# A change to a kernel

A Trainium2 kernel in Tile. Each change is traced through the code before it is run; then its result is given, and at the end why.

## The inputs

From the reference program:

~~~python
D_MODEL = 1024
BATCH = 1
SEQ = 1024
DEPTH = 1
D_MIX = D_MODEL
GROUP_W = D_MIX // 4
GRID_W = 64
NA_HEADS = 8
NA_HEAD_DIM = GROUP_W // NA_HEADS
NA_ROWS = 8
NA_COLS = 16
CONV_WIDTH = 31
POOL_WINDOWS = (2, 4, 8, 16)
POOL_GROUPS = len(POOL_WINDOWS)
POOL_GROUP_W = GROUP_W // POOL_GROUPS
SGU_HEADS = 4
SGU_HEAD_DIM = GROUP_W // SGU_HEADS
SGU_CHUNK = 128
D_IN = 8 * GROUP_W + D_MIX
RMS_EPS = 1e-6
LN_EPS = 1e-5
kernel_name = "hybrid_parallel_na_conv_pool_sgu_encoder"
_first_inputs = setup_inputs
_narrow_inputs = setup_inputs
~~~

The reference program's inputs, by name, type and shape:

~~~text
x: float32 [1, 1024, 1024]
norm_g: float32 [1, 1024]
w_in: float32 [1, 1024, 3072]
na_rpb: float32 [1, 8, 15, 31]
conv_dw_w: float32 [1, 31, 256]
conv_dw_b: float32 [1, 256]
conv_ln_g: float32 [1, 256]
conv_ln_b: float32 [1, 256]
conv_pw: float32 [1, 256, 256]
pool_w: float32 [1, 4, 64, 64]
pool_scale: float32 [1, 256]
sgu_ln_g: float32 [1, 256]
sgu_ln_b: float32 [1, 256]
sgu_w: float32 [1, 4, 128, 128]
sgu_b: float32 [1, 4, 128]
w_out: float32 [1, 1024, 1024]
final_g: float32 [1024]
~~~

## The kernel

This version passes the check below.

~~~python
import numpy as np
from contextlib import ExitStack
import concourse.bass as bass
import concourse.tile as tile
from concourse import mybir
from concourse._compat import with_exitstack
F32 = mybir.dt.float32
F32R = mybir.dt.float32r
AF = mybir.ActivationFunctionType
ALU = mybir.AluOpType
AX = mybir.AxisListType
PSUM = bass.MemoryType.PSUM
P = 128
D = 1024
S = 1024
KO = D // P
TT = S // P
GW = 256
HEADS = 8
DH = 32
GRID = 64
ROWS = 16
KH = 8
KW = 16
NR = KH + 4
CONV = 31
HALF = CONV // 2
WINDOWS = (2, 4, 8, 16)
RMS_EPS = 1e-6
LN_EPS = 1e-5
NEG = -2.0 ** 100
PAD = 32
SW = S + 2 * PAD
NSLOT = 10
RAW = 6
NP = (0, 1, 2, 3)
ATT0, ATT1, CONV0, CONV1 = 10, 38, 4, 28
T_Q, T_K, T_V, T_GA, T_GB, T_PO, T_U, T_SV, T_G = 0, 2, 4, 6, 8, 10, 12, 14, 16
def view(ap, dims):
    return bass.AP(tensor=ap.tensor, offset=ap.offset, ap=[list(ap.ap[0])] + dims)
@with_exitstack
def encoder_kernel(ctx: ExitStack, tc: tile.TileContext, a: dict, out: bass.AP):
    nc = tc.nc
    v, s, g, pe, ld = nc.vector, nc.scalar, nc.gpsimd, nc.tensor, nc.sync
    const = ctx.enter_context(tc.tile_pool(name="const", bufs=1))
    slots = ctx.enter_context(tc.tile_pool(name="slots", bufs=NSLOT))
    wpool = ctx.enter_context(tc.tile_pool(name="wpool", bufs=2))
    dram = ctx.enter_context(tc.tile_pool(name="dram", bufs=1, space=bass.MemoryType.DRAM))
    h_ctx, start_ctx = ExitStack(), ExitStack()
    hpool = h_ctx.enter_context(tc.tile_pool(name="hpool", bufs=1))
    psz = ctx.enter_context(tc.tile_pool(name="psz", bufs=2, space=PSUM))
    pss = ctx.enter_context(tc.tile_pool(name="pss", bufs=1, space=PSUM))
    pso = ctx.enter_context(tc.tile_pool(name="pso", bufs=1, space=PSUM))
    psv = ctx.enter_context(tc.tile_pool(name="psv", bufs=1, space=PSUM))
    psb = ctx.enter_context(tc.tile_pool(name="psb", bufs=1, space=PSUM))
    st = start_ctx.enter_context(tc.tile_pool(name="start", bufs=1))
    stx = start_ctx.enter_context(tc.tile_pool(name="startx", bufs=2))
    def slot(nm, dt=F32):
        return slots.tile([P, SW], dt, name=nm, tag="S")
    def vbank():
        return psv.tile([P, 512], F32, name="pv")
    def zbank():
        return psz.tile([P, 512], F32, name="z_ps", tag="z")
    def bbank():
        return psb.tile([P, 512], F32, name="b_ps", tag="b")
    x_t, xT_t = {}, {}
    bt = const.tile([P, HEADS, 2, NR, KW], F32, name="bt")
    pk = const.tile([P, 1670], F32, name="pk")
    def load_x(t):
        if t < 3:
            x_t[t] = bt.rearrange("p h a r i -> p (h a r i)")[:, t * D:(t + 1) * D]
        elif t == 6:
            x_t[t] = pk[:, 0:D]
        elif t in (4, 5):
            x_t[t] = wpool.tile([P, KO, P], F32, name="wraw").rearrange("p k c -> p (k c)")
        else:
            x_t[t] = st.tile([P, D], F32, name="x_sb", bufs=2)
        ld.dma_start(out=x_t[t], in_=a["x"][t * P:(t + 1) * P, :])
    def load_xT(t, part=0, parts=1):
        if part == 0:
            xT_t[t] = slot("xT_sb")[:, 0:D].rearrange("p (k t) -> p k t", k=KO)
        n = KO // parts
        ks = slice(part * n, part * n + n)
        ld.dma_start(out=xT_t[t][:, ks], in_=a["xT"][t][:, ks])
    wtm = []
    def load_w(n, parts=1):
        raw = (slot("wtm")[:, 0:1024] if n < 2 else st.tile([P, 1024], F32, name="wtm_raw", bufs=2)).rearrange(
            "p (k c) -> p k c", k=2)
        step = 2 // parts
        for k in range(0, 2, step):
            ld.dma_start(out=raw[:, k:k + step], in_=a["w_tm"][n][:, k:k + step])
        wtm.append((raw, st.tile([P, 2, 512], F32R, name=f"wtm_hi{n}"), st.tile([P, 2, 512], F32R, name=f"wtm_lo{n}")))
    pk_bt = st.tile([P, 284], F32, name="pk_bt")
    ohe = pk_bt[:, 0:188].rearrange("p (r x) -> p r x", r=4)
    rpb = pk_bt[:, 188:284]
    pk_early = const.tile([P, 136], F32, name="pk_early")
    g_sb, ident = pk_early[:, 0:KO], pk_early[:, KO:KO + P]
    ld.dma_start(out=pk_early, in_=a["pk_early"])
    load_xT(0, 0, 2)
    load_w(0, 2)
    load_xT(0, 1, 2)
    ld.dma_start(out=pk_bt, in_=a["pk_bt"])
    load_xT(1)
    for n in range(1, 4):
        load_w(n)
    load_xT(2)
    load_xT(3)
    load_x(0)
    load_x(4)
    load_xT(4)
    load_x(1)
    load_x(5)
    load_xT(5)
    load_x(2)
    load_x(3)
    load_xT(6)
    load_x(6)
    load_xT(7)
    load_x(7)
    ones = const.tile([P, P], F32, name="ones")
    v.memset(ones, 1.0)
    warm = const.tile([P, 1], F32, name="warm")
    s.activation(out=warm, in_=ones[:, 0:1], func=AF.Sqrt)
    mean_w = const.tile([P, P], F32, name="mean_w")
    v.memset(mean_w, 1.0 / GW)
    cvec = pk[:, 0:12].rearrange("p (n c) -> p n c", n=6)
    dw = pk[:, 12:76].rearrange("p (c k) -> p c k", c=2)
    icnt = pk[:, 76:110].rearrange("p (c k) -> p c k", c=2)
    rowm = pk[:, 110:134].rearrange("p (a r) -> p a r", a=2)
    pw = pk[:, 134:646].rearrange("p (c k) -> p c k", c=2)
    ws = pk[:, 646:1158].rearrange("p (h k) -> p h k", h=4)
    bsb = pk[:, 1158:1414].rearrange("p (c k) -> p c k", c=2)
    poolw = pk[:, 1414:1670].rearrange("p (c k) -> p c k", c=2)
    hhi = hpool.tile([P, KO, S], F32R, name="hhi")
    hlo = hpool.tile([P, KO, S], F32R, name="hlo")
    ss = st.tile([P, TT], F32, name="ss")
    rstd = st.tile([P, TT], F32, name="rstd")
    va_d = dram.tile([SW, GW], F32, name="va_d")
    zpad = st.tile([2 * PAD, GW], F32, name="zpad")
    v.memset(zpad, 0.0)
    def bias_part(i4, ps):
        for j in range(4):
            i = 4 * i4 + j
            oh = st.tile([P, P], F32, name="oh", bufs=4)
            v.tensor_copy(out=oh.rearrange("p (k r c) -> p k r c", k=4, r=4),
                          in_=view(ohe[:, 0, 15 - i:23 - i], [[8, 4], [47, 4], [1, 8]]))
            pe.matmul(ps[:, j * 96:(j + 1) * 96], lhsT=oh, rhs=rpb,
                      start=True, stop=True)
    def bias_out(i4, ps):
        for m in range(2):
            s.activation(out=bt[:, :, m, :, 4 * i4:4 * i4 + 4],
                         in_=ps[:, 0:384].rearrange("p (j h r) -> p h r j", j=4, h=HEADS), func=AF.Copy)
    def h_raw(t, ks, e):
        xT = xT_t[t]
        ts = slice(t * P, (t + 1) * P)
        e.tensor_tensor(out=xT[:, ks], in0=xT[:, ks],
                        in1=g_sb[:, ks].unsqueeze(2).broadcast_to([P, ks.stop - ks.start, P]), op=ALU.mult)
        s.activation(out=hhi[:, ks, ts], in_=xT[:, ks], func=AF.Copy)
        v.tensor_tensor(out=hlo[:, ks, ts], in0=xT[:, ks], in1=hhi[:, ks, ts], op=ALU.subtract)
    def h_rstd(t):
        xs = x_t[t]
        s.activation(out=xs, in_=xs, func=AF.Square, accum_out=ss[:, t:t + 1])
        v.tensor_scalar(out=rstd[:, t:t + 1], in0=ss[:, t:t + 1], scalar1=1.0 / D, scalar2=RMS_EPS,
                        op0=ALU.mult, op1=ALU.add)
        s.activation(out=rstd[:, t:t + 1], in_=rstd[:, t:t + 1], func=AF.Sqrt)
        v.reciprocal(out=rstd[:, t:t + 1], in_=rstd[:, t:t + 1])
    def h_gain(t):
        g.tensor_tensor(out=xT_t[t], in0=xT_t[t], in1=g_sb.unsqueeze(2).broadcast_to([P, KO, P]), op=ALU.mult)
    def h_norm(t):
        xT = xT_t[t]
        ts = slice(t * P, (t + 1) * P)
        diag = stx.tile([P, P], F32, name="diag")
        v.tensor_scalar(out=diag, in0=ident, scalar1=rstd[:, t:t + 1], scalar2=None, op0=ALU.mult)
        rb = rbank(t)
        pe.matmul(rb, lhsT=ones, rhs=diag, start=True, stop=True)
        v.tensor_tensor(out=xT, in0=xT, in1=rb.unsqueeze(1).broadcast_to([P, KO, P]), op=ALU.mult)
        s.activation(out=hhi[:, :, ts], in_=xT, func=AF.Copy)
        (g if t in NP else v).tensor_tensor(out=hlo[:, :, ts], in0=xT, in1=hhi[:, :, ts], op=ALU.subtract)
    def tm_mm(t, z, c):
        ts = slice(t * P, (t + 1) * P)
        _, hi, lo = wtm[c]
        for n, (ha, wa) in enumerate(((hhi, hi), (hlo, hi), (hhi, lo))):
            for k in range(2):
                pe.matmul(z, lhsT=ha[:, 2 * c + k, ts], rhs=wa[:, k, :], start=(c == 0 and n == 0 and k == 0),
                          stop=(c == 3 and n == 2 and k == 1))
    va_t, vn, vnv = {}, [], []
    def tm_out(t, z):
        if not vn:
            vn.extend(slot("vn") for _ in range(2))
            vnv.extend(w[:, 0:1024].rearrange("p (n c) -> p n c", c=P) for w in vn)
        sc = rstd[:, t:t + 1] if t < RAW else 1.0
        va = stx.tile([P, GW], F32, name="va")
        s.activation(out=va, in_=z[:, 0:GW], func=AF.Copy, scale=sc)
        for c in range(2):
            zc = z[:, GW + c * P:GW + (c + 1) * P]
            if t < RAW:
                v.tensor_scalar(out=vnv[c][:, t, :], in0=zc, scalar1=sc, scalar2=None, op0=ALU.mult)
            else:
                v.tensor_copy(out=vnv[c][:, t, :], in_=zc)
        for r in range(2):
            row = PAD + t // 2 * 256 + (2 * (t % 2) + r) * 8
            dst = va_d[row:row + 8, :]
            ld.dma_start(out=bass.AP(tensor=dst.tensor, offset=dst.offset, ap=[[32 * GW, 8], [GW, 8], [1, GW]]),
                        in_=va[64 * r:64 * r + 64, :])
    z0, z1 = zbank(), zbank()
    r_sa = pss.tile([P, 2, 256], F32, name="sa", tag="sa").rearrange("p h x -> p (h x)")
    b_sb = pss.tile([P, 2, 512], F32, name="sb", tag="sb")
    banks = [b_sb[:, 0], b_sb[:, 1], pso.tile([P, 512], F32, name="ac"), bbank()]
    rbanks = [r_sa, None]
    def rbank(t):
        n, j = divmod((t - RAW) % TT, 4)
        if rbanks[n] is None:
            rbanks[n] = bbank()
        return rbanks[n][:, j * P:(j + 1) * P]
    for _ in range(10):
        pe.matmul(r_sa[:, 0:P], lhsT=ones, rhs=ones, start=True, stop=True)
    for c in range(4):
        raw, hi, lo = wtm[c]
        ks = slice(2 * c, 2 * c + 2)
        h_raw(0, ks, v)
        if c == 0:
            for k in range(2):
                s.activation(out=hi[:, k], in_=raw[:, k], func=AF.Copy)
        else:
            s.activation(out=hi, in_=raw, func=AF.Copy)
        v.tensor_tensor(out=lo[:, 0], in0=raw[:, 0], in1=hi[:, 0], op=ALU.subtract)
        g.tensor_tensor(out=lo[:, 1], in0=raw[:, 1], in1=hi[:, 1], op=ALU.subtract)
        h_raw(1, ks, v)
        tm_mm(0, z0, c)
        tm_mm(1, z1, c)
        bias_part(c, banks[c])
    h_raw(2, slice(0, KO), g)
    h_rstd(0)
    h_raw(3, slice(0, KO), g)
    h_rstd(1)
    tm_out(0, z0)
    tm_out(1, z1)
    for t in range(2, TT):
        z = vbank() if t % 3 == 2 else zbank()
        for c in range(4):
            tm_mm(t, z, c)
        if t < RAW:
            h_rstd(t)
        if t == 2:
            for c in range(4):
                bias_out(c, banks[c])
        if 2 <= t and t + 2 < TT:
            if t + 2 < RAW:
                h_raw(t + 2, slice(0, KO), g)
            else:
                h_gain(t + 2)
                h_rstd(t + 2)
                h_norm(t + 2)
        if t - 2 < RAW:
            h_norm(t - 2)
        tm_out(t, z)
        if t == 6:
            ld.dma_start(out=pk, in_=a["pk"])
            ld.dma_start(out=bass.AP(tensor=va_d.tensor, offset=va_d.offset,
                                     ap=[[(PAD + S) * GW, 2], [GW, PAD], [1, GW]]), in_=zpad)
    for t in range(TT - 2, RAW):
        h_norm(t)
    stat = st.tile([P, TT, 2], F32, name="stat")
    for c in range(2):
        s.activation(out=vn[c][:, 0:S], in_=vn[c][:, 0:S], func=AF.Gelu_apprx_tanh)
    for t in range(TT):
        bn = stx.tile([P, 2, 6], F32, name="bn")
        for c in range(2):
            v.bn_stats(out=bn[:, c, :], in_=vnv[c][:, t, :])
        v.bn_aggr(out=stat[:, t, :], in_=bn)
    srs = st.tile([P, TT], F32, name="srs")
    v.tensor_scalar(out=srs, in0=stat[:, :, 1], scalar1=LN_EPS, scalar2=None, op0=ALU.add)
    s.activation(out=srs, in_=srs, func=AF.Sqrt)
    v.reciprocal(out=srs, in_=srs)
    for c in range(2):
        for t in range(TT):
            v.tensor_scalar(out=vnv[c][:, t, :], in0=vnv[c][:, t, :], scalar1=stat[:, t, 0:1], scalar2=srs[:, t:t + 1],
                            op0=ALU.subtract, op1=ALU.mult)
    rs = st.tile([P, 4 * P], F32, name="rs")
    g.partition_all_reduce(rs, ws.rearrange("p h k -> p (h k)"), P, bass.bass_isa.ReduceOp.add)
    for c in range(2):
        for hh in range(2):
            hs = slice(64 * hh, 64 * hh + 64)
            v.scalar_tensor_tensor(out=bsb[hs, c, :], in0=rs[hs, (2 * c + hh) * P:(2 * c + hh + 1) * P],
                                   scalar=cvec[hs, 5, c:c + 1], in1=bsb[hs, c, :], op0=ALU.mult, op1=ALU.add)
    for m, rows in ((0, range(9, 12)), (1, range(4))):
        for r in rows:
            v.tensor_scalar(out=bt[:, :, m, r, :], in0=bt[:, :, m, r, :], scalar1=rowm[:, m, r:r + 1], scalar2=None,
                            op0=ALU.add)
    v.tensor_scalar(out=dw, in0=dw, scalar1=0.5, scalar2=None, op0=ALU.mult)
    dw2 = dw.rearrange("p c (j e) -> p c j e", e=2)
    dws = const.tile([P, 2, 16], F32, name="dws")
    v.tensor_tensor(out=dws, in0=dw2[:, :, :, 0], in1=dw2[:, :, :, 1], op=ALU.add)
    start_ctx.close()
    att_ctx = ExitStack()
    at = att_ctx.enter_context(tc.tile_pool(name="att", bufs=2, reuse_waits="tile"))
    hc, cc, qkt, ya = [slot("ch")], [], [], []
    qkt.append([slot(n, F32R) for n in ("qhi", "qlo", "khi", "klo")])
    cc.append(slot("cc"))
    hc.append(slot("ch"))
    ya.append(slot("ya"))
    qkt.append([slot(n, F32R) for n in ("qhi", "qlo", "khi", "klo")])
    cc.append(slot("cc"))
    ut = [slot("u") for _ in range(2)]
    ya.append(slot("ya"))
    pt = [[slot(n) for n in ("px", "pa", "pb")] for _ in range(2)]
    yr = {kt: slot("yr") for kt in (6, 7, 4, 5)}
    sq = [slot("sq") for _ in range(2)]
    yb = [slot("yb") for _ in range(2)]
    wts = {}
    def prep(ct):
        raw = wpool.tile([P, KO, P], F32, name="wraw")
        ld.dma_start(out=raw, in_=a["w_in"][ct])
        wts[ct] = []
        for q in range(2):
            hi = wpool.tile([P, 4, P], F32R, name="whi", bufs=3)
            lo = wpool.tile([P, 4, P], F32R, name="wlo", bufs=3)
            s.activation(out=hi, in_=raw[:, 4 * q:4 * q + 4], func=AF.Copy)
            g.tensor_tensor(out=lo, in0=raw[:, 4 * q:4 * q + 4], in1=hi, op=ALU.subtract)
            wts[ct].append((hi, lo))
    def gemm_bank(ct, b):
        z = zbank()
        n = 0
        for q in range(2):
            hi, lo = wts[ct][q]
            for wa, ha in ((hi, hhi), (lo, hhi), (hi, hlo)):
                for k in range(4):
                    pe.matmul(z, lhsT=wa[:, k, :], rhs=ha[:, 4 * q + k, b * 512:(b + 1) * 512],
                              start=(n == 0), stop=(n == 3 * KO - 1))
                    n += 1
        return z
    q_d = dram.tile([2, 2, DH, 4, 4, 256], F32, name="q_d")
    k_d = dram.tile([2, 2, DH, 4, SW], F32, name="k_d")
    o_d = dram.tile([2, 4, 4, 256], F32, name="o_d")
    r_d = dram.tile([2, 4, S], F32, name="r_d")
    def evac_q(hg):
        hi, lo = qkt[hg][0:2]
        def f(b, z):
            zv = z.rearrange("p (r b i) -> p b r i", r=8, b=4)
            hv, lv = (t[:, 0:S].rearrange("p (b r i) -> p b r i", b=4, r=16)[:, :, 8 * b:8 * b + 8] for t in (hi, lo))
            s.activation(out=hv, in_=zv, func=AF.Copy)
            v.tensor_tensor(out=lv, in0=zv, in1=hv, op=ALU.subtract)
            if b == 1:
                for n, src in enumerate((hi, lo)):
                    for bb in range(4):
                        ld.dma_start(out=q_d[hg, n, :, bb].rearrange("d h x -> h d x"),
                                     in_=src[:, bb * 256:(bb + 1) * 256].bitcast(F32))
        return f
    def evac_k(hg):
        hi, lo = qkt[hg][2:4]
        def f(b, z):
            if b == 0:
                for t in (hi, lo):
                    v.memset(t[:, 0:PAD].bitcast(F32), 0.0)
                    v.memset(t[:, PAD + S:SW].bitcast(F32), 0.0)
            for k in range(2):
                o = PAD + (2 * b + k) * 256
                zv = z[:, k * 256:(k + 1) * 256].rearrange("p (r x c) -> p x r c", r=4, x=8)
                hv, lv = (t[:, o:o + 256].rearrange("p (x r c) -> p x r c", r=4, x=8) for t in (hi, lo))
                s.activation(out=hv, in_=zv, func=AF.Copy)
                v.tensor_tensor(out=lv, in0=zv, in1=hv, op=ALU.subtract)
            if b == 1:
                for n, src in enumerate((hi, lo)):
                    ld.dma_start(out=k_d[hg, n].rearrange("d h x -> h d x"), in_=src.bitcast(F32))
        return f
    qm_d = dram.tile([P, S], F32, name="qm_d")
    kc_d = dram.tile([32, SW], F32, name="kc_d")
    for dst, name, rows, n in ((qm_d, "qmask", P, S), (kc_d, "kcol", 32, SW)):
        raw = at.tile([P, 1280], F32, name="T", bufs=3)[0:rows, 0:n]
        rnd = at.tile([P, 1280], F32R, name="T", bufs=3)[0:rows, 0:n]
        ld.dma_start(out=raw, in_=a[name])
        s.activation(out=rnd, in_=raw, func=AF.Copy)
        ld.dma_start(out=dst, in_=rnd.bitcast(F32))
    groups = [(hg, b) for hg in range(2) for b in range(4)]
    kst, vk, qst, pts = {}, {}, {}, {}
    def att_loads(gi):
        hg, b = groups[gi]
        vk[gi] = at.tile([P, 4, P], F32, name="vk")
        src = va_d[64 * b:64 * b + P, hg * P:(hg + 1) * P]
        ld.dma_start(out=vk[gi], in_=bass.AP(tensor=src.tensor, offset=src.offset,
                                             ap=[[GW, P], [256 * GW, 4], [1, P]]))
        qst[gi] = at.tile([P, 4, 256], F32R, name="qst")
        for n in range(2):
            src = q_d[hg, n, :, b]
            ld.dma_start(out=qst[gi][64 * n:64 + 32 * n].bitcast(F32),
                         in_=bass.AP(tensor=src.tensor, offset=src.offset, ap=[[0, 2 - n], [4096, DH], [1, 1024]]))
        ld.dma_start(out=qst[gi][96:128].rearrange("p h x -> p (h x)").bitcast(F32), in_=qm_d[32 * b:32 * b + 32])
    def att_keys(hg, h):
        kst[hg, h] = at.tile([P, SW], F32R, name="kst", bufs=4)
        ld.dma_start(out=kst[hg, h][0:64].bitcast(F32), in_=k_d[hg, :, :, h].rearrange("l d x -> (l d) x"))
        ld.dma_start(out=kst[hg, h][64:96].bitcast(F32), in_=k_d[hg, 0, :, h])
        ld.dma_start(out=kst[hg, h][96:128].bitcast(F32), in_=kc_d)
    def att_scores(j):
        gi, hp = j // 2, j % 2
        hg, b = groups[gi]
        if b == 0:
            for h in (2 * hp, 2 * hp + 1):
                att_keys(hg, h)
        if hp == 0 and gi not in qst:
            att_loads(gi)
        if hp == 1 and gi + 1 < len(groups) and groups[gi + 1][0] == hg:
            att_loads(gi + 1)
        h0 = 4 * hg + 2 * hp
        mf = bt[:, h0:h0 + 2].rearrange("p h a r i -> p h (a r i)")
        sa = pss.tile([P, 2, 256], F32, name="sa", tag="sa")
        sb = pss.tile([P, 2, 512], F32, name="sb", tag="sb")
        for i in range(2):
            h = 2 * hp + i
            kk, qq = kst[hg, h], qst[gi]
            def keys(kt):
                o = kt * 256 + 64 * b
                return kk[:, o:o + P]
            def qs(r0, r1):
                return qq[:, h, r0 * KW:r1 * KW]
            pe.matmul(sa[:, i, 0:128], lhsT=keys(0), rhs=qs(0, 8), start=True, stop=True)
            pe.matmul(sa[:, i, 128:256], lhsT=keys(3), rhs=qs(8, 16), start=True, stop=True)
            pe.matmul(sb[:, i, 0:192], lhsT=keys(1), rhs=qs(0, 12), start=True, stop=True)
            pe.matmul(sb[:, i, 192:384], lhsT=keys(2), rhs=qs(4, 16), start=True, stop=True)
        T = at.tile([P, 2, 640], F32, name="T", bufs=3)
        v.scalar_tensor_tensor(out=T[:, :, 0:256], in0=sa, scalar=DH ** -0.5, in1=mf[:, :, 64:320],
                               op0=ALU.mult, op1=ALU.add)
        v.scalar_tensor_tensor(out=T[:, :, 256:640], in0=sb[:, :, 0:384], scalar=DH ** -0.5, in1=mf,
                               op0=ALU.mult, op1=ALU.add)
        M = at.tile([P, 2, 256], F32, name="M", bufs=1)
        fold(M, T, ALU.max)
        R = at.tile([P, 2, 256], F32, name="R", bufs=3)
        g.partition_all_reduce(R.rearrange("p h x -> p (h x)"), M.rearrange("p h x -> p (h x)"), P,
                               bass.bass_isa.ReduceOp.max)
        pts[j] = (T, R)
    def att_exp(j):
        T, R = pts[j]
        v.tensor_tensor(out=T[:, :, 0:256], in0=T[:, :, 0:256], in1=R, op=ALU.subtract)
        tv = T[:, :, 256:640].rearrange("p h (a x) -> p h a x", a=2)
        v.tensor_tensor(out=tv, in0=tv, in1=view(R[:, 0, 0:192], [[256, 2], [64, 2], [1, 192]]), op=ALU.subtract)
        s.activation(out=T, in_=T, func=AF.Exp)
        fold(R, T, ALU.add)
    def fold(o, T, op):
        v.tensor_tensor(out=o.rearrange("p h (a x) -> p h a x", a=2),
                        in0=T[:, :, 0:256].rearrange("p h (a x) -> p h a x", a=2),
                        in1=view(T[:, 0, 256:384], [[640, 2], [256, 2], [1, 128]]), op=op)
        mid = o[:, :, 64:192].rearrange("p h (a x) -> p h a x", a=2)
        v.tensor_tensor(out=mid, in0=mid, in1=view(T[:, 0, 448:512], [[640, 2], [-64, 2], [1, 64]]), op=op)
    def att_out(gi):
        hg, b = groups[gi]
        pv = vbank()
        for kt, c0, c1, o0 in ((0, 0, 128, 0), (3, 128, 256, 128), (1, 256, 448, 0), (2, 448, 640, 64)):
            for h in range(4):
                pe.matmul(pv[32 * h:32 * h + 32, o0:o0 + c1 - c0], lhsT=vk[gi][:, kt, 32 * h:32 * h + 32],
                          rhs=pts[2 * gi + h // 2][0][:, h % 2, c0:c1], start=(kt == 0), stop=(kt == 2),
                          skip_group_check=True)
        for h in range(4):
            pe.matmul(pv[32 * h:32 * h + 32, 256:512], lhsT=ones[:, 0:32], rhs=pts[2 * gi + h // 2][1][:, h % 2],
                      start=False, stop=True, skip_group_check=True)
        yw = ya[hg][:, 0:S].rearrange("p (r k c) -> p r k c", k=4, c=KW)
        s.activation(out=yw[:, :, b, :], in_=pv[:, 0:256].rearrange("p (r c) -> p r c", c=KW), func=AF.Copy)
        o = at.tile([P, 512], F32, name="sg")[:, 0:256]
        s.activation(out=o, in_=pv[:, 256:512], func=AF.Copy)
        ld.dma_start(out=o_d[hg, :, b], in_=o[0:P:DH])
        if b < 3:
            return
        den = at.tile([P, 32], F32, name="den", bufs=1)
        rec = at.tile([P, 2, 640], F32, name="T", bufs=3).rearrange("p h x -> p (h x)")[:, 0:S]
        ld.dma_start(out=den, in_=o_d[hg].rearrange("h k (x y) -> (h k x) y", y=32))
        v.reciprocal(out=den, in_=den)
        ld.dma_start(out=r_d[hg].rearrange("h (x y) -> (h x) y", y=32), in_=den)
        src = r_d[hg]
        ld.dma_start(out=rec, in_=bass.AP(tensor=src.tensor, offset=src.offset, ap=[[S, 4], [0, DH], [1, S]]))
        for k in range(2):
            rs = slice(8 * k, 8 * k + 8)
            v.tensor_tensor(out=yw[:, rs], in0=yw[:, rs],
                            in1=rec.rearrange("p (k r c) -> p r k c", k=4, c=KW)[:, rs], op=ALU.mult)
    def att_steps():
        n = 2 * len(groups)
        for j in range(n + 2):
            if j >= 3 and j % 2 == 1:
                att_out(j // 2 - 1)
            if j < n:
                att_scores(j)
            if 1 <= j <= n:
                att_exp(j - 1)
            yield
    def evac_gb(c):
        h = hc[c]
        def f(b, z):
            if b == 0:
                v.memset(h[:, 0:HALF], 0.0)
                v.memset(h[:, HALF + S:2 * HALF + S], 0.0)
            s.activation(out=h[:, HALF + b * 512:HALF + (b + 1) * 512], in_=z, func=AF.Tanh, scale=0.5)
        return f
    def evac_ga(c):
        h = hc[c]
        def f(b, z):
            sl = slice(HALF + b * 512, HALF + (b + 1) * 512)
            v.scalar_tensor_tensor(out=h[:, sl], in0=h[:, sl], scalar=1.0, in1=z, op0=ALU.add, op1=ALU.mult)
        return f
    def conv_steps():
        for c in range(2):
            h, o = hc[c], cc[c]
            he = h.rearrange("p (n e) -> p n e", e=2)
            d0 = at.tile([P, 528], F32, name="d0", bufs=1)
            d1 = at.tile([P, 528], F32, name="d1", bufs=1)
            y0, y1 = o[:, 0:512], o[:, 512:1024]
            ac = pso.tile([P, 512], F32, name="ac")
            def tap(src, w):
                v.scalar_tensor_tensor(out=ac, in0=src, scalar=w, in1=ac, op0=ALU.mult, op1=ALU.add)
            s.activation(out=ac, in_=he[:, 0:512, 1], func=AF.Identity, scale=dws[:, c, 0:1], bias=cvec[:, 0, c:c + 1])
            for j in range(1, 16):
                tap(he[:, j:j + 512, 1], dws[:, c, j:j + 1])
                yield
            s.activation(out=y0, in_=ac, func=AF.Copy)
            v.tensor_tensor(out=d1[:, 0:526], in0=he[:, 1:527, 0], in1=he[:, 0:526, 1], op=ALU.subtract)
            yield
            for j in range(15):
                tap(d1[:, j:j + 512], dw2[:, c, j, 1:2])
                yield
            s.activation(out=y1, in_=ac, func=AF.Copy)
            s.activation(out=ac, in_=y0, func=AF.Copy)
            v.tensor_tensor(out=d0[:, 0:527], in0=he[:, 0:527, 0], in1=he[:, 0:527, 1], op=ALU.subtract)
            yield
            for j in range(16):
                tap(d0[:, j:j + 512], dw2[:, c, j, 0:1])
                yield
            s.activation(out=y0, in_=ac, func=AF.Copy)
    s_d = dram.tile([2, 4, 256], F32, name="s_d")
    def conv_norm():
        for b in range(2):
            sl = slice(b * 512, (b + 1) * 512)
            both = sq[0][:, sl]
            v.tensor_tensor(out=both, in0=cc[0][:, sl], in1=cc[1][:, sl], op=ALU.add)
            mu = bbank()
            pe.matmul(mu, lhsT=mean_w, rhs=both, start=True, stop=True)
            for c in range(2):
                v.tensor_tensor(out=cc[c][:, sl], in0=cc[c][:, sl], in1=mu, op=ALU.subtract)
        for c in range(2):
            s.activation(out=sq[c][:, 0:S], in_=cc[c][:, 0:S], func=AF.Square)
        v.tensor_tensor(out=sq[0][:, 0:S], in0=sq[0][:, 0:S], in1=sq[1][:, 0:S], op=ALU.add)
        yield
        var = bbank()
        for q in range(4):
            pe.matmul(var[32 * q:32 * q + 32, 0:256], lhsT=mean_w[:, 0:32], rhs=sq[0][:, q * 256:(q + 1) * 256],
                      start=True, stop=True, skip_group_check=True)
        o = at.tile([P, 512], F32, name="sg")[:, 0:256]
        s.activation(out=o, in_=var[:, 0:256], func=AF.Copy)
        ld.dma_start(out=s_d[0], in_=o[0:P:32])
        cr = const.tile([P, TT], F32, name="cr")
        ld.dma_start(out=cr, in_=s_d[0].rearrange("q (x y) -> (q x) y", y=TT))
        v.tensor_scalar(out=cr, in0=cr, scalar1=LN_EPS, scalar2=None, op0=ALU.add)
        s.activation(out=cr, in_=cr, func=AF.Sqrt)
        v.reciprocal(out=cr, in_=cr)
        ld.dma_start(out=s_d[1].rearrange("q (x y) -> (q x) y", y=TT), in_=cr)
        rb = sq[1][:, 0:S]
        ld.dma_start(out=rb, in_=s_d[1].rearrange("q x -> (q x)").partition_broadcast(P))
        yield
        for c in range(2):
            v.tensor_tensor(out=cc[c][:, 0:S], in0=cc[c][:, 0:S], in1=rb, op=ALU.mult)
        for c in range(2):
            t = sq[c][:, 0:S]
            s.activation(out=cc[c][:, 0:S], in_=cc[c][:, 0:S], func=AF.Identity, scale=cvec[:, 1, c:c + 1],
                         bias=cvec[:, 2, c:c + 1])
            s.activation(out=t, in_=cc[c][:, 0:S], func=AF.Tanh, scale=0.5)
            v.scalar_tensor_tensor(out=cc[c][:, 0:S], in0=t, scalar=1.0, in1=cc[c][:, 0:S], op0=ALU.add, op1=ALU.mult)
        yield
        for c in range(2):
            for b in range(2):
                sl = slice(b * 512, (b + 1) * 512)
                ps = bbank()
                for k in range(2):
                    pe.matmul(ps, lhsT=pw[:, k, c * P:(c + 1) * P], rhs=cc[k][:, sl], start=(k == 0), stop=(k == 1))
                s.activation(out=yb[c][:, 0:S].rearrange("p (n e) -> p n e", e=2)[:, :, b], in_=ps, func=AF.Copy, scale=0.5)
            yield
    yd_d = dram.tile([2, P, S], F32, name="yd_d")
    def evac_u(c):
        u = ut[c]
        def f(b, z):
            sl = slice(b * 512, (b + 1) * 512)
            s.activation(out=u[:, sl], in_=z, func=AF.Gelu_apprx_tanh)
            ps = bbank()
            for j in range(4):
                n = 4 * b + j
                for hh in range(2):
                    pe.matmul(ps[64 * hh:64 * hh + 64, j * P:(j + 1) * P], lhsT=vnv[c][:, n, 64 * hh:64 * hh + 64],
                              rhs=ws[:, 2 * c + hh, :], start=True, stop=True)
            psv = ps.rearrange("p (n q) -> p n q", q=P)
            v.scalar_tensor_tensor(out=psv, in0=psv, scalar=cvec[:, 4, c:c + 1],
                                   in1=bsb[:, c, :].unsqueeze(1).broadcast_to([P, 4, P]), op0=ALU.mult, op1=ALU.add)
            v.tensor_tensor(out=u[:, sl], in0=ps, in1=u[:, sl], op=ALU.mult)
            if b == 1:
                ld.dma_start(out=yd_d[c], in_=u[:, 0:S])
        return f
    yc_d = dram.tile([2, P, S], F32, name="yc_d")
    def evac_p(c):
        x, ta, tb = pt[c]
        def f(b, z):
            if b == 0:
                v.memset(x[:, 0:8], 0.0)
                v.memset(x[:, 8 + S:16 + S], 0.0)
            s.activation(out=x[:, 8 + b * 512:8 + (b + 1) * 512], in_=z, func=AF.Copy)
            if b == 0:
                return
            W = S + 16
            up, dn = slice(64, 128), slice(0, 64)
            g.tensor_tensor(out=ta[:, 1:W], in0=x[:, 0:W - 1], in1=x[:, 1:W], op=ALU.add)
            if c == 0:
                g.tensor_tensor(out=tb[up, 2:W - 1], in0=ta[up, 1:W - 2], in1=ta[up, 3:W], op=ALU.add)
            else:
                g.tensor_tensor(out=tb[:, 2:W - 1], in0=ta[:, 1:W - 2], in1=ta[:, 3:W], op=ALU.add)
                g.tensor_tensor(out=ta[:, 4:W - 3], in0=tb[:, 2:W - 5], in1=tb[:, 6:W - 1], op=ALU.add)
                g.tensor_tensor(out=tb[up, 8:W - 8], in0=ta[up, 4:W - 12], in1=ta[up, 12:W - 4], op=ALU.add)
            v.tensor_copy(out=tb[dn, 8:8 + S], in_=ta[dn, 8:8 + S])
            g.tensor_tensor(out=tb[:, 8:16], in0=tb[:, 8:16], in1=icnt[:, c, 0:8], op=ALU.mult)
            g.tensor_tensor(out=tb[:, S:8 + S], in0=tb[:, S:8 + S], in1=icnt[:, c, 8:16], op=ALU.mult)
            v.scalar_tensor_tensor(out=tb[:, 8:8 + S], in0=tb[:, 8:8 + S], scalar=icnt[:, c, 16:17], in1=x[:, 8:8 + S],
                                   op0=ALU.mult, op1=ALU.subtract)
            for q in range(2):
                ps = bbank()
                pe.matmul(ps, lhsT=poolw[:, c, :], rhs=tb[:, 8 + q * 512:8 + (q + 1) * 512], start=True, stop=True)
                s.activation(out=x[:, q * 512:(q + 1) * 512], in_=ps, func=AF.Copy, scale=cvec[:, 3, c:c + 1])
            ld.dma_start(out=yc_d[c], in_=x[:, 0:S])
        return f
    y = {0: ya[0], 1: ya[1], 2: yb[0], 3: yb[1]}
    y.update(yr)
    def evac_g(kt, src):
        def f(b, z):
            br = y[kt]
            sl = slice(b * 512, (b + 1) * 512)
            if b == 0 and src is not None:
                ld.dma_start(out=br[:, 0:S], in_=src)
            sg = at.tile([P, 512], F32, name="sg")
            s.activation(out=sg, in_=z, func=AF.Tanh, scale=0.5)
            if src is not None:
                v.tensor_tensor(out=z, in0=z, in1=br[:, sl], op=ALU.mult)
                v.scalar_tensor_tensor(out=br[:, sl], in0=sg, scalar=1.0, in1=z, op0=ALU.add, op1=ALU.mult)
            else:
                v.scalar_tensor_tensor(out=sg, in0=sg, scalar=1.0, in1=z, op0=ALU.add, op1=ALU.mult)
                v.tensor_tensor(out=br[:, sl], in0=sg, in1=br[:, sl], op=ALU.mult)
        return f
    work = []
    for c in range(2):
        work += [(T_GB + c, evac_gb(c)), (T_GA + c, evac_ga(c)), (T_Q + c, evac_q(c)), (T_K + c, evac_k(c))]
    work += [(T_U, evac_u(0)), (T_U + 1, evac_u(1)), (T_PO, evac_p(0)), (T_PO + 1, evac_p(1))]
    work += [(T_G + kt, evac_g(kt, src)) for kt, src in
             ((6, yd_d[0]), (7, yd_d[1]), (4, yc_d[0]), (5, yc_d[1]), (0, None), (2, None), (3, None), (1, None))]
    def done(bank, count, b0, b1):
        return 0 if bank < b0 else -(-count * (min(bank, b1) - b0 + 1) // (b1 - b0 + 1))
    att, conv, norm = att_steps(), conv_steps(), conv_norm()
    prep(work[0][0])
    bank = 0
    for n, (ct, evac) in enumerate(work):
        if n + 1 < len(work):
            prep(work[n + 1][0])
        for b in range(2):
            evac(b, gemm_bank(ct, b))
            bank += 1
            for gen, count, b0, b1 in ((att, 18, ATT0, ATT1), (conv, 97, CONV0, CONV1), (norm, 5, CONV1 + 1, CONV1 + 5)):
                if b0 <= bank:
                    for _ in range(done(bank, count, b0, b1) - done(bank - 1, count, b0, b1)):
                        next(gen, None)
    for _ in att:
        pass
    for _ in norm:
        pass
    korder = (6, 7, 4, 5, 2, 3, 0, 1)
    yhi, ylo = {}, {}
    def ysplit(kt):
        s.activation(out=yhi[kt], in_=y[kt][:, 0:S], func=AF.Copy)
        v.tensor_tensor(out=ylo[kt], in0=y[kt][:, 0:S], in1=yhi[kt], op=ALU.subtract)
    def wo_pair(j, half, hi, lo):
        raw = wpool.tile([P, 2, 512], F32, name="wraw")
        kt = korder[2 * j]
        ld.dma_start(out=raw, in_=a["w_out"][kt * P:(kt + 2) * P, half * 512:(half + 1) * 512].rearrange(
            "(q p) n -> p q n", p=P))
        for q in range(2):
            s.activation(out=hi[q], in_=raw[:, q], func=AF.Copy)
            g.tensor_tensor(out=lo[q], in0=raw[:, q], in1=hi[q], op=ALU.subtract)
    def wo_first(j):
        hi = [wpool.tile([P, 512], F32R, name="whi", bufs=3) for _ in range(2)]
        lo = [wpool.tile([P, 512], F32R, name="wlo", bufs=3) for _ in range(2)]
        wo_pair(j, 0, hi, lo)
        return hi, lo
    nxt = wo_first(0)
    yhi[6], ylo[6] = (slot(n, F32R)[:, 0:S] for n in ("yhi", "ylo"))
    ysplit(6)
    att_ctx.close()
    h_ctx.close()
    late = ctx.enter_context(tc.tile_pool(name="late", bufs=1, reuse_waits="tile"))
    for kt in korder[1:]:
        yhi[kt] = late.tile([P, S], F32R, name=f"yhi{kt}")
        ylo[kt] = late.tile([P, S], F32R, name=f"ylo{kt}")
    fs = const.tile([P, TT, 4], F32, name="fs")
    fg = late.tile([P, D], F32, name="fg")
    wh = [late.tile([P, 2, 512], F32R, name="wh", bufs=4) for _ in range(4)]
    wl = [late.tile([P, 2, 512], F32R, name="wl", bufs=4) for _ in range(4)]
    def out_banks():
        sa = pss.tile([P, 2, 256], F32, name="sa", tag="sa").rearrange("p h x -> p (h x)")
        sb = pss.tile([P, 2, 512], F32, name="sb", tag="sb")
        pv = pso.tile([P, 512], F32, name="ac")
        return [sa, sb[:, 0], sb[:, 1], pv, bbank(), vbank()] + [zbank() for _ in range(2)]
    acc = out_banks()
    ysplit(korder[1])
    for j in range(4):
        whi, wlo = nxt
        if j < 3:
            nxt = wo_first(j + 1)
            for q in range(2):
                ysplit(korder[2 * j + 2 + q])
        for q in range(2):
            kt = korder[2 * j + q]
            for t in range(TT):
                ts = slice(t * P, (t + 1) * P)
                for n, (y_, w_) in enumerate(((yhi, whi), (yhi, wlo), (ylo, whi))):
                    pe.matmul(acc[t], lhsT=y_[kt][:, ts], rhs=w_[q],
                              start=(j == 0 and q == 0 and n == 0), stop=(j == 3 and q == 1 and n == 2))
    ld.dma_start(out=fg, in_=a["final_g"].partition_broadcast(P))
    for j in range(4):
        wo_pair(j, 1, [wh[j][:, q] for q in range(2)], [wl[j][:, q] for q in range(2)])
    def add_x(t, r, z, c0, c1, f):
        v.scalar_tensor_tensor(out=r[:, c0:c1], in0=z, scalar=0.5, in1=r[:, c0:c1], op0=ALU.mult, op1=ALU.add)
        jk = late.tile([P, 512], F32, name="jk", bufs=2)
        s.activation(out=jk[:, 0:c1 - c0], in_=r[:, c0:c1], func=AF.Square, accum_out=f)
    res = []
    for t in range(TT):
        r = slot("res")[:, 0:D]
        ld.dma_start(out=r, in_=a["x"][t * P:(t + 1) * P, :])
        f = fs[:, t, 0:1]
        add_x(t, r, acc[t], 0, 512, f)
        v.tensor_scalar(out=f, in0=f, scalar1=1.0 / D, scalar2=RMS_EPS, op0=ALU.mult, op1=ALU.add)
        v.tensor_tensor(out=r[:, 0:512], in0=r[:, 0:512], in1=fg[:, 0:512], op=ALU.mult)
        res.append(r)
    banks = out_banks()
    for t in range(TT):
        ts = slice(t * P, (t + 1) * P)
        r, o = res[t], banks[t]
        cuts = ((0, 512),) if t < TT - 1 else ((0, 256), (256, 512))
        f = fs[:, t, 0:1]
        for i, (c0, c1) in enumerate(cuts):
            if i == 1:
                o = bbank()
            for j in range(4):
                for q in range(2):
                    kt = korder[2 * j + q]
                    for n, (y_, w_) in enumerate(((yhi, wh), (yhi, wl), (ylo, wh))):
                        pe.matmul(o[:, c0:c1], lhsT=y_[kt][:, ts], rhs=w_[j][:, q, c0:c1],
                                  start=(j == 0 and q == 0 and n == 0), stop=(j == 3 and q == 1 and n == 2))
            add_x(t, r, o[:, c0:c1], 512 + c0, 512 + c1, fs[:, t, 1 + i:2 + i])
            v.tensor_scalar(out=fs[:, t, 3:4], in0=fs[:, t, 1 + i:2 + i], scalar1=1.0 / D, scalar2=f, op0=ALU.mult,
                            op1=ALU.add)
            f = fs[:, t, 3:4]
        s.activation(out=f, in_=f, func=AF.Sqrt)
        v.reciprocal(out=f, in_=f)
        s.activation(out=r[:, 0:512], in_=r[:, 0:512], func=AF.Copy, scale=f)
        v.scalar_tensor_tensor(out=r[:, 512:1024], in0=r[:, 512:1024], scalar=f, in1=fg[:, 512:1024], op0=ALU.mult,
                               op1=ALU.mult)
        for half in range(2):
            sl = slice(half * 512, (half + 1) * 512)
            (s if half == 0 and t == TT - 1 else ld).dma_start(out=out[t * P:(t + 1) * P, sl], in_=r[:, sl])
def _constants():
    p = np.arange(P)
    jr = (p // 8) % 4
    ident = np.eye(P, dtype=np.float32)
    ohe = np.zeros((P, 4, 47), np.float32)
    for q in range(P):
        if q % 32 < 31:
            ohe[q, q // 32, q % 32 + 8] = 1.0
    rp = np.arange(NR)
    dr = jr[:, None] - (rp[None, :] - 4)
    rowm = np.where(np.stack([dr >= -4, dr <= 3], 1), 0.0, NEG).astype(np.float32)
    kcol = (np.arange(SW) // 32 * 8 + np.arange(SW) % 8) % 32 == np.arange(32)[:, None]
    qmask = np.zeros((4, 32, 4, ROWS, KW), np.float32)
    for b in range(4):
        c = 16 * b + np.arange(KW)
        start = np.clip(c - KW // 2, 0, GRID - KW)
        key = 16 * b - 8 + (np.arange(32) - 16 * b) % 32
        ok = (key[:, None] >= start[None, :]) & (key[:, None] < start[None, :] + KW)
        qmask[b] = np.where(ok, 0.0, NEG)[:, None, None, :]
    icnt = np.zeros((P, 2, 17), np.float32)
    for q in range(P):
        for c in range(2):
            w = WINDOWS[2 * c + q // 64]
            t = np.concatenate([np.arange(8), np.arange(S - 8, S)])
            cnt = np.clip(t - w // 2 + w, 0, S) - np.clip(t - w // 2, 0, S)
            icnt[q, c, 0:16] = w / cnt
            icnt[q, c, 16] = 1.0 / w
    return dict(ident=ident, ohe=ohe, rowm=rowm, kcol=kcol.astype(np.float32), qmask=qmask.reshape(P, S),
                icnt=icnt)
def layout(inputs):
    f = {k: np.asarray(x) for k, x in inputs.items()}
    x = f["x"][0]
    def per_ch(t):
        return t.reshape(2, P).T
    w_in = f["w_in"][0]
    w_tm = np.concatenate([w_in[:, 512:768], w_in[:, 1792:2048]], 1)
    a = dict(
        x=x,
        w_tm=w_tm.reshape(4, 2, P, 512).transpose(0, 2, 1, 3),
        xT=x.T.reshape(KO, P, TT, P).transpose(2, 1, 0, 3),
        w_in=w_in.reshape(KO, P, 24, P).transpose(2, 1, 0, 3),
        w_out=f["w_out"][0],
        final_g=f["final_g"],
    )
    k = _constants()
    rev = f["na_rpb"][0].transpose(2, 0, 1)[:, :, ::-1]
    rpb = np.zeros((4, 32, HEADS, NR), np.float32)
    for jr in range(4):
        rpb[jr, 0:31] = rev[:, :, 3 - jr:15 - jr]
    cvec = np.stack([per_ch(f[n][0]) for n in ("conv_dw_b", "conv_ln_g", "conv_ln_b", "pool_scale", "sgu_ln_g",
                                               "sgu_ln_b")], 1)
    dw = np.zeros((P, 2, CONV + 1), np.float32)
    dw[:, :, 0:CONV] = f["conv_dw_w"][0].T.reshape(2, P, CONV).transpose(1, 0, 2)
    pw = f["conv_pw"][0].reshape(2, P, GW).transpose(1, 0, 2)
    ws = f["sgu_w"][0].transpose(2, 0, 1)
    bsb = np.broadcast_to(f["sgu_b"][0].reshape(2, 2, 1, P).transpose(1, 2, 0, 3), (2, 64, 2, P))
    poolw = np.zeros((2, 64, 2, 2, 64), np.float32)
    for j in range(4):
        poolw[j % 2, :, j // 2, j % 2, :] = f["pool_w"][0][j]
    def pack(*ts):
        return np.concatenate([np.asarray(t).reshape(P, -1) for t in ts], 1)
    a["pk_early"] = pack(f["norm_g"][0].reshape(KO, P).T, k["ident"])
    a["pk_bt"] = pack(k["ohe"], rpb)
    a["pk"] = pack(cvec, dw, k["icnt"], k["rowm"], pw, ws, bsb, poolw)
    a["qmask"], a["kcol"] = k["qmask"], k["kcol"]
    return {k: np.ascontiguousarray(t) for k, t in a.items()}
def kernel(**inputs):
    import concourse.bacc as _bacc
    from concourse.bass_utils import run_bass_kernel_spmd as _run
    nc = _bacc.Bacc("TRN2", target_bir_lowering=False, num_devices=1)
    arrays, aps = {}, {}
    for name, t in layout(inputs).items():
        arrays[f"in_{name}_dram"] = t
        aps[name] = nc.dram_tensor(f"in_{name}_dram", t.shape, mybir.dt.from_np(t.dtype), kind="ExternalInput").ap()
    o = nc.dram_tensor("out_0_dram", (S, D), F32, kind="ExternalOutput").ap()
    with tile.TileContext(nc, schedule_with_timeline_sim=True) as tc:
        encoder_kernel(tc, aps, o)
    r = _run(nc, [arrays], core_ids=[0])
    return r.results[0]["out_0_dram"].reshape(1, S, D)
~~~

## The check

Each version is built for the chip and then run in the instruction-level simulator with its race detector on. The run must end, and the outputs must be finite and agree with the reference within bounds. A version can fail by a data race, a semaphore race, a deadlock, NaN or inf, wrong values, a read of memory that it has not written, or a refusal by the build. The simulator fills memory that was never written with NaN and refuses most reads of bytes that still belong to an earlier tile. Tile gives a tile its slot at its first write; tiles of one tag take their slots in the order in which the code first writes them, while other ready work may be reordered; a deadlock over slots is found when the kernel is built.

## Change 1, to the kernel above

~~~diff
--- before.py
+++ after.py
@@ -127,7 +127,6 @@
     dw = pk[:, 12:76].rearrange("p (c k) -> p c k", c=2)
     icnt = pk[:, 76:110].rearrange("p (c k) -> p c k", c=2)
     rowm = pk[:, 110:134].rearrange("p (a r) -> p a r", a=2)
-    pw = pk[:, 134:646].rearrange("p (c k) -> p c k", c=2)
     ws = pk[:, 646:1158].rearrange("p (h k) -> p h k", h=4)
     bsb = pk[:, 1158:1414].rearrange("p (c k) -> p c k", c=2)
     poolw = pk[:, 1414:1670].rearrange("p (c k) -> p c k", c=2)
@@ -560,12 +559,23 @@
             s.activation(out=t, in_=cc[c][:, 0:S], func=AF.Tanh, scale=0.5)
             v.scalar_tensor_tensor(out=cc[c][:, 0:S], in0=t, scalar=1.0, in1=cc[c][:, 0:S], op0=ALU.add, op1=ALU.mult)
         yield
+        def parts(hi, x):
+            lo = x.bitcast(F32R)
+            s.activation(out=hi, in_=x, func=AF.Copy)
+            v.tensor_tensor(out=lo, in0=x, in1=hi, op=ALU.subtract)
+            return hi, lo
+        pwh, pwl = (w.rearrange("p (c k) -> p c k", c=2) for w in
+                    parts(at.tile([P, 528], F32R, name="d0", bufs=1)[:, 0:512], pk[:, 134:646]))
+        ch = [parts(sq[c].bitcast(F32R)[:, 0:S], cc[c][:, 0:S]) for c in range(2)]
         for c in range(2):
             for b in range(2):
                 sl = slice(b * 512, (b + 1) * 512)
                 ps = bbank()
+                n = 0
                 for k in range(2):
-                    pe.matmul(ps, lhsT=pw[:, k, c * P:(c + 1) * P], rhs=cc[k][:, sl], start=(k == 0), stop=(k == 1))
+                    for w, h in ((pwh, ch[k][0]), (pwl, ch[k][0]), (pwh, ch[k][1])):
+                        pe.matmul(ps, lhsT=w[:, k, c * P:(c + 1) * P], rhs=h[:, sl], start=(n == 0), stop=(n == 5))
+                        n += 1
                 s.activation(out=yb[c][:, 0:S].rearrange("p (n e) -> p n e", e=2)[:, :, b], in_=ps, func=AF.Copy, scale=0.5)
             yield
     yd_d = dram.tile([2, P, S], F32, name="yd_d")
~~~

### Trace

1. Inventory.
 - Hunk 1 deletes the view `pw = pk[:, 134:646]`.
 - Hunk 2 adds `parts(hi, x)`. ScalarE writes an F32R copy into `hi`, then VectorE writes the remainder over `x` through `x.bitcast(F32R)`.
 - `pwh` is a third tile named "d0" in pool `at` (`bufs=1`, 528 columns). `pwl` lies over `pk[:, 134:646]`.
 - `ch[c]` is the high part in `sq[c]` and the low part over `cc[c]`. Both are tiles of tag "S", pool `slots`, `bufs=NSLOT`, which is 10.
 - The projection goes from 2 F32 matmuls to 6 F32R matmuls per `ps = bbank()` (tag "b", `bufs=1`). `start` is at n == 0 and `stop` at n == 5.

2. Is `pw` still read anywhere? Its only reader was the old matmul line, now replaced. `pk` is filled by DMA at t == 6, and columns 134:646 have no other view once `pw` is gone, so overwriting them harms nothing. `ws` begins at 646.

3. The "d0" slot. `conv_steps` makes d0 for c = 0 and c = 1. Each c yields 15+1+15+1+16 = 48 times, 96 in all, and the 97th `next` runs the tail copy. The driver gives conv 97 steps by bank 28, and norm begins at bank 29. The last `tap(d0...)` is therefore written before the new d0 tile. Its shape matches, 528 x 4 B. Columns 0:512 are written by the copy and rearranged to [P, 2, 256], and `w[:, k, c*P:(c+1)*P]` stays within 256. This slot is available.

4. Values. `hi` is x rounded and `lo` is x - hi, so w·x is about wh·xh + wl·xh + wh·xl. The loop tuples are (pwh, ch[k][0]), (pwl, ch[k][0]), (pwh, ch[k][1]), which are those three terms. With two k there are six matmuls, n from 0 to 5, so the flags fit. The in-place subtract reads and writes the same elements at the same position. Each output is 512 fp32, one bank. The operands are in SBUF and the output in PSUM, as the engine requires.

5. Old contents of `sq`. In the third norm step `t = sq[c][:, 0:S]` is written by Tanh and read by `scalar_tensor_tensor`. The new copy into `sq[c]` comes after that read, and Tile orders write after read. No data is lost, but the last reader of `sq` has moved: formerly that VectorE instruction in step 3, now `rhs=h[:, sl]` in the matmuls of c = 1, b = 1, in step 5. Does the "S" tag still have room?

6. When the norm steps run. Work item n covers banks 2n+1 and 2n+2. The order is GB0, GA0, Q0, K0, GB1, GA1, Q1, K1, U0, U1, P0, P1, G6, G7, G4, G5, G0, G2, G3, G1, for n = 0..19. The norm range is (5, 29, 33), one step per bank:
 - Step 1 at bank 29 (G4, b = 0).
 - Step 2 at bank 30.
 - Step 3 at bank 31 (G5, b = 0).
 - Step 4, holding the new splits and c = 0, at bank 32 (G5, b = 1).
 - Step 5, holding c = 1, at bank 33.

7. Holders of tag "S" when step 4 first writes `yb[0]`:
 - `yr[6]`, `yr[7]`, `yr[4]`, `yr[5]`: written by `ld.dma_start(out=br[:, 0:S], in_=src)` at banks 25, 27, 29, 31 and read last by `ysplit` after the loop. That is 4.
 - `ya[0]`: written by `att_out(0)`, and read at G0 and in `ysplit`. 1.
 - `ya[1]`: first written by `att_out(4)`, at j = 11, the 12th attention step. The count ceil(18·(bank-9)/29) is ceil(11.17) = 12 at bank 27, so it is already held. 1.
 - `cc[0]`, `cc[1]`: 2. `sq[0]`, `sq[1]`: 2.
 The total is 10, the whole tag. The ch, q/k, u, px/pa/pb and vn tiles have had their last accesses and hold nothing.

8. Check against the passing code. There `sq` ends in step 3, leaving 8 holders, and `yb[0]`, `yb[1]` make 10. The old count fits exactly. With `sq` alive through step 5, `yb[0]` is the eleventh tile.

9. Could `yb[0]` simply wait for `sq` or `cc`? Follow c = 0, b = 0. Six matmuls fill `ps`. Then `s.activation(out=yb[c]..., in_=ps, ...)` is the first write of `yb[0]` and needs a slot. The next projection, c = 0, b = 1, calls `bbank()`, and `psb` has `bufs=1`. That second tile can take the bank only after the first `ps` is read, which the waiting activation does. The c = 1 matmuls need later "b" tiles still, and they are the last readers of `sq[0]`, `sq[1]`, `cc[0]` and `cc[1]`.

10. The cycle is: `yb[0]` write → a free "S" slot → the last matmul of c = 1 → the "b" bank → the `yb[0]` write. Can another holder leave first? `ysplit(kt)` reads `yr`, `ya` and `yb` after the loop. `ysplit(6)` writes `yhi[6]` and `ylo[6]`, themselves "S" tiles first written after `yb`, so `yr[6]` cannot be released ahead of `yb[0]`. `yr[7]`, `yr[4]` and `yr[5]` are split into pool `late`, which opens after `h_ctx.close()` and depends on the remaining gemms. `ya[1]` and `ya[0]` still await the G1 and G0 gates, and their splits go into pool `late` as well. Also, the `evac_p` users of tag "b" are finished, and only the waiting activation frees the bank. Reordering of ready work does not help, because every candidate depends on this chain.

11. The remaining place: the `at` pool is still open at bank 33, since `att_ctx.close()` comes after the loop. The new d0 tile's lifetime is in order.

12. Weighing. The split arithmetic, operand types, flags and the d0 reuse hold. The extended life of `sq` needs 11 slots of a tag that has 10, and the one-bank "b" tag shuts the only way out. This does not depend on the schedule. The forecast is a slot deadlock, found when the kernel is built, before any value could be compared.

Verdict before the run: it deadlocks (chance of passing: 4 in 100).

### Result

The version deadlocked.

~~~text
DeadlockException: Deadlock detected!
Tile b_ps_2631 (needed by I-2632, InstMatmult from kernel.py::577) is waiting for a slot of tag 'b' of pool 'psb' (bufs=1); all of that tag's slots are held by b_ps_2623.
Tile yb_713 (needed by I-2630, InstActivation from kernel.py::579) is waiting for a slot of tag 'S' of pool 'slots' (bufs=10); all of that tag's slots are held by cc_690, cc_697, sq_711, sq_712, ya_692, ya_700, yr_707, yr_708, yr_709, yr_710.
Tile sg_2879 (needed by I-2880, InstActivation from kernel.py::639) is waiting for a slot of tag 'sg' (without tag= or offset=, a tile's tag is its name) of pool 'att' (bufs=2); all of that tag's slots are held by sg_2806, sg_2840.
Tile z_ps_2945 (needed by I-2946, InstMatmult from kernel.py::327) is waiting for a slot of tag 'z' of pool 'psz' (bufs=2); all of that tag's slots are held by z_ps_2854, z_ps_2916.
Tile wraw_3121 (needed by I-3122, InstDMACopy from kernel.py::680) is waiting for a slot of tag 'wraw' (without tag= or offset=, a tile's tag is its name) of pool 'wpool' (bufs=2); all of that tag's slots are held by wraw_3007, wraw_3059.
Tile whi_3004 (needed by I-3011, InstActivation from kernel.py::683) is waiting for a slot of tag 'whi' (without tag= or offset=, a tile's tag is its name) of pool 'wpool' (bufs=3); all of that tag's slots are held by whi_2846, whi_2850, whi_3003.
If the tiles on a line above must be live at the same time, raise bufs= for their tag or give some of them another tag.
  line 841, in kernel: with tile.TileContext(nc, schedule_with_timeline_sim=True) as tc:
~~~

## Trying a fix

Steps 7 to 10 found this: `yb_713` waits behind ten "S" holders, `sq_711` and `sq_712` among them, while `b_ps_2631` waits for `b_ps_2623`. The high halves must leave `sq`; tag "wraw" has 1024-column slots that turn over without any norm step.

~~~diff
--- before.py
+++ after.py
@@ -567,5 +567,5 @@
         pwh, pwl = (w.rearrange("p (c k) -> p c k", c=2) for w in
                     parts(at.tile([P, 528], F32R, name="d0", bufs=1)[:, 0:512], pk[:, 134:646]))
-        ch = [parts(sq[c].bitcast(F32R)[:, 0:S], cc[c][:, 0:S]) for c in range(2)]
+        ch = [parts(wpool.tile([P, S], F32R, name="wraw"), cc[c][:, 0:S]) for c in range(2)]
         for c in range(2):
             for b in range(2):
~~~

`sq` again ends in the third norm step, so `yb[0]` and `yb[1]` make ten "S" holders. Two "wraw" tiles of 4096 bytes fit the existing slots. They wait only for the weight splits of G5 and G0, and the next `prep` waits for the norm matmuls, which need no "wraw" tile: no cycle. The remaining risk is a hidden fault in the F32R views of `cc` and `pk`, never yet run, but each is written through F32R before its matmuls. Chance of passing: 88 in 100.

The patched version was refused by the build.

~~~text
DOES NOT COMPILE: [INTERNAL_ERROR] [NCC_INLA001] Unhandled exception with message: === BIR verification failed ===
Reason: Instruction output is consumed by FP32r matmult I-2627 but is not rounded to FP32r
Instruction: I-137
Opcode: DMACopy
Instruction Source: (DMACopy: I-137)Source Kernel "kernel:"File "kernel.py",line 78
Output index: 0
Argument AP:
Access Pattern: [[1670,128],[1,1024]]
Offset: 0
Memory Location: {pk_91}@SB<0,28800>(128x6680)#Internal DebugInfo: <pk_91||[128, 1670]>
[cut]
~~~

### A second try, on top of the first

The first patch removed the slot deadlock, and the build went on to a fault behind it. The verifier names I-137, the DMACopy that `load_x(6)` issues into `pk[:, 0:D]`. Its output in `pk_91` spans columns 0 to 1023, and FP32r matmul I-2627 reads that tile; the only such reader is `pwl`, columns 134:646. The later rounded subtract over those columns did not satisfy the verifier, so an unrounded earlier write counts. `lo = x.bitcast(F32R)` in `parts` brings this about. The same slip is at `cc[c]`, which ScalarE and VectorE write as F32 before its low half goes over it. A repair has to give every low half a tile written only as F32R: the finished "d1" slot serves `pwl`, and one 512-column block at a time lets two "wraw" tiles hold both halves of both channels.

~~~diff
--- before.py
+++ after.py
@@ -560,20 +560,22 @@
             v.scalar_tensor_tensor(out=cc[c][:, 0:S], in0=t, scalar=1.0, in1=cc[c][:, 0:S], op0=ALU.add, op1=ALU.mult)
         yield
-        def parts(hi, x):
-            lo = x.bitcast(F32R)
+        def parts(hi, lo, x):
             s.activation(out=hi, in_=x, func=AF.Copy)
             v.tensor_tensor(out=lo, in0=x, in1=hi, op=ALU.subtract)
             return hi, lo
         pwh, pwl = (w.rearrange("p (c k) -> p c k", c=2) for w in
-                    parts(at.tile([P, 528], F32R, name="d0", bufs=1)[:, 0:512], pk[:, 134:646]))
-        ch = [parts(wpool.tile([P, S], F32R, name="wraw"), cc[c][:, 0:S]) for c in range(2)]
-        for c in range(2):
-            for b in range(2):
-                sl = slice(b * 512, (b + 1) * 512)
+                    parts(at.tile([P, 528], F32R, name="d0", bufs=1)[:, 0:512],
+                          at.tile([P, 528], F32R, name="d1", bufs=1)[:, 0:512], pk[:, 134:646]))
+        for b in range(2):
+            sl = slice(b * 512, (b + 1) * 512)
+            ch = [wpool.tile([P, 2, 512], F32R, name="wraw") for _ in range(2)]
+            for k in range(2):
+                parts(ch[0][:, k], ch[1][:, k], cc[k][:, sl])
+            for c in range(2):
                 ps = bbank()
                 n = 0
                 for k in range(2):
-                    for w, h in ((pwh, ch[k][0]), (pwl, ch[k][0]), (pwh, ch[k][1])):
-                        pe.matmul(ps, lhsT=w[:, k, c * P:(c + 1) * P], rhs=h[:, sl], start=(n == 0), stop=(n == 5))
+                    for w, h in ((pwh, ch[0]), (pwl, ch[0]), (pwh, ch[1])):
+                        pe.matmul(ps, lhsT=w[:, k, c * P:(c + 1) * P], rhs=h[:, k], start=(n == 0), stop=(n == 5))
                         n += 1
                 s.activation(out=yb[c][:, 0:S].rearrange("p (n e) -> p n e", e=2)[:, :, b], in_=ps, func=AF.Copy, scale=0.5)
~~~

All four matmul operands now lie in tiles that only F32R instructions write, and the three product terms stay. Tag "S" still counts ten. Block 1 takes two more "wraw" tiles while the raw weights of G2 hold one; those are split once the G0 gemm ends, which needs no norm step, so there is no cycle. "d1" has its last reader in the conv steps. What remains is a slot order miscounted, or a numerical bound. Chance of passing: 88 in 100.

The patched version passed the check.

The run confirms that the patched version builds and agrees with the reference in the simulator; it was not run on a chip. The patch cures both faults and keeps all three product terms. The raw weights of G2 now wait for block 0's projections to free a "wraw" slot. The second try's "written only as F32R" is stricter than the rule: the passing kernel fills `kst` and `qst` by DMA through `.bitcast(F32)` and reads them as F32R operands. No run tested the "d1" hunk or the move off `cc` alone, and the verifier's message, as printed, did not name `cc`. Tag "T" also has wide enough slots, untried.

## Why change 1 failed

The deciding rule comes from the code and the message: a tile keeps its slot until its last access. Before the change `sq` ended ahead of the projection, so eight holders plus two `yb` filled the tag.

The first try's run adds a second rule: a DMA that brings unrounded values of a kernel input, through an F32 view, into a tile that an FP32r matmul reads makes the verifier refuse the build. A rounded write over the same columns does not excuse an earlier unrounded one. The old F32 matmuls did not fall under it.

On a chip. The build stops while the instructions are being ordered, so no program exists and nothing reaches a chip.

The trace in hindsight. The forecast was right, and steps 7 to 10 decided it.

Step 12 is false where it says "needs 11 slots": `yb[1]` is first written at c = 1, b = 0, while the c = 1, b = 1 matmuls still read `sq` and `cc`. Ten holders plus two `yb` make 12. Step 10 is imprecise where its cycle names the last matmul of c = 1: `sq[0]` is last read by the second matmul of c = 1, b = 1, which also needs a later "b" bank, so the cycle stands.

Step 12 also says that the operand types hold, and step 2 that overwriting the `pw` columns "harms nothing". No data is lost there, but the first try's build refused `pk` as an FP32r operand. Step 2 is also false where it says that columns 134:646 "have no other view": `x_t[6]` is `pk[:, 0:D]`, and the DMA of `load_x(6)` through that view is the write that the verifier named. The deadlock had hidden this.

The result settles the doubt in step 10 whether another holder could leave first: none did. The patched version ran the three-term split, the `start` and `stop` flags and the "d0" reuse of steps 3 and 4, and they passed.

To carry over. When a change makes a scratch tile of a shared tag an operand of later matmuls, recount that tag's live tiles at each first write before the new last reader. Then check whether those matmuls need a PSUM bank that the waiting write must empty. For an F32R operand, look at every earlier write to what it reads as well, and ask whether the values written were rounded: a view through `bitcast(F32R)` over unrounded F32 data can be refused by the build.
